# A change to a kernel

A Trainium2 kernel in Tile. Each change is traced through the code before it is run; then its result is given, and at the end why.

## The inputs

From the reference program:

~~~python
D_MODEL = 1024
BATCH = 1
SEQ = 2048
DEPTH = 1
PLE_DIM = 256
D_MIX = D_MODEL
W_GRP = D_MIX // 4
N_HEADS_GRP = 4
HEAD_DIM = W_GRP // N_HEADS_GRP
GMLP_CHUNK = 128
RGLRU_CONV = 4
RGLRU_C = 8.0
HGRN_CHUNK = 64
POOL_WINDOWS = (2, 4, 8, 16)
D_FF = 2816
FFN_CONV = 3
EPS = 1e-6
COLS_A = 2 * W_GRP
COLS_B = 2 * W_GRP
COLS_C = 4 * W_GRP
COLS_D = W_GRP
OFF_B = COLS_A
OFF_C = OFF_B + COLS_B
OFF_D = OFF_C + COLS_C
D_PROJ = OFF_D + COLS_D
kernel_name = "hymba_style_gmlp_rglru_hgrn2_pool_hybrid"
~~~

The reference program's inputs, by name, type and shape:

~~~text
x: float32 [1, 2048, 1024]
p: float32 [1, 1, 2048, 256]
norm1_g: float32 [1, 1024]
w_in: float32 [1, 1024, 2304]
a_ln_g: float32 [1, 256]
a_ln_b: float32 [1, 256]
a_ws: float32 [1, 4, 128, 128]
a_bs: float32 [1, 4, 128]
b_conv_w: float32 [1, 4, 256]
b_conv_b: float32 [1, 256]
b_wa: float32 [1, 4, 64, 64]
b_ba: float32 [1, 256]
b_wx: float32 [1, 4, 64, 64]
b_bx: float32 [1, 256]
b_lam: float32 [1, 256]
c_lb: float32 [1, 256]
c_norm_g: float32 [1, 64]
d_w: float32 [1, 4, 64, 64]
d_scale: float32 [1, 256]
w_out: float32 [1, 1024, 1024]
norm2_g: float32 [1, 1024]
w_up: float32 [1, 1024, 5632]
ffn_conv_w: float32 [1, 3, 5632]
ffn_conv_b: float32 [1, 5632]
w_down: float32 [1, 2816, 1024]
norm3_g: float32 [1, 1024]
w_pe: float32 [1, 256, 1024]
w_pg: float32 [1, 1024, 1024]
final_g: float32 [1024]
~~~

## The kernel

This version passes the check below. Parts that the changes do not touch are left out, as marked.

~~~python
import itertools
from contextlib import ExitStack
from types import SimpleNamespace
import numpy as np
import concourse.bass as bass
import concourse.tile as tile
from concourse import mybir
from concourse.masks import make_identity
from concourse._compat import with_exitstack
F32 = mybir.dt.float32
F32R = mybir.dt.float32r
BF16 = mybir.dt.bfloat16
# ... lines 13 to 16 left out
P = 128
D = 1024
KD = 8
C = 512
NT = 4
FF = 2816
NJ = FF // P
EPS = 1e-6
ZCOL = dict(f0=1280, f1=1408, q0=1024, q1=1152, xb0=512, xb1=640, d0=2048, d1=2176,
            gb0=768, gb1=896, g0=1792, g1=1920, u0=0, u1=128)
ZB = list(ZCOL)
W_Z = {n: i for i, n in enumerate(ZB)}
W_IV = 14
W_OUT = W_IV + 4
W_UP = W_OUT + 8
W_DN = W_UP + 2 * NJ
W_PG = W_DN + NJ
W_PE = W_PG + 8
W_ALL = W_PE + 2
CN = {}
_n = 0
for _name, _w in (("g1", 8), ("g2", 8), ("g3", 8), ("cw", 8), ("cb", 2), ("ba", 2), ("bx", 2), ("lam", 2),
                  ("clb", 2), ("cng", 1), ("ds", 2), ("lg", 2), ("lb", 2), ("fg", 8), ("fw", 132), ("fb", 44)):
# ... lines 40 to 59 stand in the diff
    mhalf = cst.tile([P, 16], F32, tag="mhalf", name="mhalf")
    G.memset(mhalf, -0.5)
    ones = cst.tile([P, P], F32, tag="ones", name="ones")
    V.memset(ones, 1.0)
    onesr = cst.tile([P, P], F32R, tag="onesr", name="onesr")
    V.tensor_copy(onesr, ones)
    def cc(name, i=0, n=1):
        return col[:, CN[name] + i:CN[name] + i + n]
    ctx.enter_context(tc.manual_schedule(engines={nc.tensor.engine}))
    order = []
    for c in range(NCH):
        order += [W_Z[n] for n in ("f0", "f1", "q0", "q1")] + [W_IV + i for i in range(4)]
        order += [W_Z[n] for n in ("xb0", "xb1", "d0")]
# ... lines 73 to 126 stand in the diff
    def w_take(expect):
        wpos[2] += 1
        i, hi, lo = wq.pop(0)
# ... lines 130 to 136 stand in the diff
        S.activation(hi, src, AF.Copy)
        lo = mk(name + "l")
        (eng or G).tensor_tensor(lo, src, hi.bitcast(F32), op=ALU.subtract)
        return hi, lo
    def block_k(ps, w, hT, k, terms=((1, 0), (0, 1), (0, 0))):
        ks = slice(k * P, (k + 1) * P)
        for i, (a, b) in enumerate(terms):
            T.matmul(ps, w[a][:, ks], hT[k][b], start=(k == 0 and i == 0), stop=(k == KD - 1 and i == 2))
    def block(wi, hT):
        wh, wl = w_next(wi)
        ps = pm.tile([P, C], F32, tag="mm", name="mm")
        for k in range(KD):
            block_k(ps, (wh, wl), hT, k)
        return ps
    def moving(acc, wi, act, first, last, tokens=False, ts=slice(0, C)):
        wh, wl = w_next(wi)
        for i in range(4):
            for k in range(2):
                ah, al = (a[:, ts] for a in act[k])
                f, l = first and k == 0, last and k == 1
                sl = slice(i * P, (i + 1) * P)
                if tokens:
                    wsl = slice(k * C, (k + 1) * C)
                    T.matmul(acc[i], al[:, sl], wh[:, wsl], start=f, stop=False)
                    T.matmul(acc[i], ah[:, sl], wl[:, wsl], start=False, stop=False)
                    T.matmul(acc[i], ah[:, sl], wh[:, wsl], start=False, stop=l)
                else:
                    wsl = slice(k * C + i * P, k * C + (i + 1) * P)
                    T.matmul(acc[i][:, ts], wl[:, wsl], ah, start=f, stop=False)
                    T.matmul(acc[i][:, ts], wh[:, wsl], al, start=False, stop=False)
                    T.matmul(acc[i][:, ts], wh[:, wsl], ah, start=False, stop=l)
    def acc4(n=NT):
# ... lines 169 to 177 stand in the diff
            G.tensor_tensor(sq, xb, xb, op=ALU.mult)
        else:
            S.activation(sq, xb, AF.Square)
        if N.n:
            V.tensor_tensor(N.sum, N.sum, sq, op=ALU.add)
        N.n += 1
    def n_split(N, eng=None):
        N.hls = split(N.sum, "ns", eng, N.hl)
    def n_ss(N, whole=False, eng=None):
        nt = N.sums[0].shape[1] // P
        ps = px.tile([P, C], F32, tag="mx", name="mx")
        ms = sm.tile([P, nt], F32, tag="ms", name="ms")
        if N.hls:
            for i, t in enumerate(N.hls):
                T.matmul(ps, onesr, t, start=(i == 0), stop=(i == 1))
            dg = N.tmp().rearrange("p (a b) -> p a b", a=nt)
            V.tensor_tensor(dg, ps.rearrange("p (a b) -> p a b", a=nt),
                            ident.unsqueeze(1).broadcast_to([P, nt, P]), op=ALU.mult)
            V.tensor_reduce(ms, dg, axis=mybir.AxisListType.X, op=ALU.add)
            V.tensor_scalar(ms, ms, 1.0 / D, EPS, op0=ALU.mult, op1=ALU.add)
        else:
            for i in range(nt):
                for t in N.sums:
# ... lines 201 to 208 stand in the diff
            e.tensor_tensor(d, ident.unsqueeze(1).broadcast_to(sh), t.unsqueeze(2).broadcast_to(sh), op=ALU.mult)
            return d.rearrange("p a b -> p (a b)")
# ... lines 211 to 219 stand in the diff
        n = N.d[0][1].shape[1]
        ps = px.tile([P, C], F32, tag="mx", name="mx")[:, :n]
        for i, (o, d) in enumerate(N.d):
            T.matmul(ps, o, d, start=(i == 0), stop=(i == len(N.d) - 1))
        N.rb = ps
        if not psum:
            N.rb = N.rbt()[:, :n]
            S.activation(N.rb, ps, AF.Copy)
    def n_gain(N, xb, gname, k):
        a = N.tmp()
        V.scalar_tensor_tensor(a, xb, cc(gname, k), N.rb, op0=ALU.mult, op1=ALU.mult)
        return a
    def n_out(N, xb, gname, k, hkt=None, eng=None):
        return split(n_gain(N, xb, gname, k), "hT", eng, hkt)
    def gained(ps, g, name):
        hi = hkt(name + "h")
        S.activation(hi, ps, AF.Identity, scale=g)
        lo = hkt(name + "l")
        V.scalar_tensor_tensor(lo, ps, g, hi.bitcast(F32), op0=ALU.mult, op1=ALU.subtract)
# ... lines 239 to 246 stand in the diff
                t = xp.tile([P, 2, C], F32, tag="x", name="x")
                nc.sync.dma_start(t, src[c, :, 2 * i:2 * i + 2])
                xs += [t[:, 0], t[:, 1]]
            return xs
        xs0 = []
        for k in range(KD):
            if k % 2 == 0:
                t = xp.tile([P, 2, C], F32, tag="x", name="x")
            xs0.append(t[:, k % 2])
# ... lines 256 to 280 left out
        mf = xp.tile([P, 7, 64], F32, tag="xo", name="mf", bufs=4)
# ... lines 282 to 286 left out
        def half(name, shape=None, dt=F32):
            return m1.tile(shape or [P, C], dt, tag="half", name=name, bufs=3)
        def hs(h):
            return slice(h * 64, (h + 1) * 64)
        def n_new1(tag="qk"):
            sr = mt("s4", "nl", [P, 2, 16 + C])
            ta = mt("s2", "na", [P, 2, 16 + C])
            tb = mt(tag, "nb")
            tmp = itertools.cycle([ta[:, 0, :C], ta[:, 1, :C], tb[:, 0], tb[:, 1]])
            dg = iter([mt(f"kg{i}", "nd", [P, C], dt=F32R) for i in range(2)])
            hl = iter(())
            if tag == "qk":
                t = mt("xc", "ns", dt=F32R)
                hl = iter([t[:, 0], t[:, 1]])
            return n_new(lambda: sr[:, 0, :C], lambda: sr[:, 1, :C], lambda: next(tmp), lambda dt: next(dg),
                         lambda name: next(hl))
        def c_f(st, fb, ps=None):
# ... lines 304 to 312 left out
        def c_q(st, fb, ps=None):
# ... lines 314 to 320 left out
            for i in range(2):
                sl = slice(i * 256, (i + 1) * 256)
# ... lines 323 to 325 left out
            for i in range(2):
                sl = slice(i * 256, (i + 1) * 256)
# ... lines 328 to 378 left out
        def c_diag(st):
            st.al = sm.tile([P, 16], F32, tag="al", name="al")
# ... lines 381 to 389 left out
                ps = pa.tile([P, 2, 2, P], F32, tag="acc", name="acc")
# ... lines 391 to 394 left out
        def c_kv(st):
            st.s = []
            for i in range(2):
                pkv = pa.tile([P, 2, 2, P], F32, tag="acc", name="acc")
# ... lines 399 to 402 left out
                for n in range(2):
                    cur = sidx[0]
# ... lines 405 to 415 left out
                pso = pa.tile([P, 2, 2, P], F32, tag="acc", name="acc")
# ... lines 417 to 457 left out
        def c_out(st):
            for fb in range(2):
                pst = px.tile([P, C], F32, tag="mx", name="mx")
                for n in range(NT):
                    T.transpose(pst[:, n * P:(n + 1) * P], st.o[n // 2][:, n % 2, fb * P:(fb + 1) * P], ident)
                gs = st.gs[:, fb]
                V.scalar_tensor_tensor(gs, pst, hng, gs, op0=ALU.mult, op1=ALU.mult)
                st.mix[4 + fb] = split(gs, "mx", V)
# ... lines 466 to 531 left out
            return xp.tile([P, C], F32R, tag="xo", name=name, bufs=4)
# ... lines 533 to 556 left out
        def b_gates(st):
            t2 = mt("t2")
            ti = mt("ti")
# ... lines 560 to 565 left out
                ps = pa.tile([P, C], F32, tag="acc", name="acc")
# ... lines 567 to 569 left out
        def b_scan(st):
            t2, ti, xc = st.t2, st.ti, st.xc
# ... lines 572 to 596 left out
        def d_in(st, fb):
# ... lines 598 to 607 left out
            W = 16 + C
            s2 = mt("s2", shape=[P, 2, W])
            s4 = mt("s4", shape=[P, 2, W])
            st.pl = s2[:, :, 16:]
            lo, up = hs(0), hs(1)
# ... lines 613 to 616 left out
            first = half("first", [P, 2, 16]) if st.c == 0 else None
# ... lines 618 to 629 left out
                ps = pa.tile([P, C], F32, tag="acc", name="acc")
                bdmm(ps, 4 + fb, st.ps[fb])
                st.mix[6 + fb] = gained(ps, cc("ds", fb), "mx")
        with tc.manual_schedule(engines={nc.vector.engine, nc.scalar.engine}):
# ... lines 634 to 647 left out
            psf = [pa.tile([P, C], F32, tag="acc", name="acc") for _ in range(2)]
# ... lines 649 to 671 left out
            psq = [pm.tile([P, C], F32, tag="mm", name="mm")]
# ... lines 673 to 682 left out
            h1 = [split(a, "hT", V) for a in a01]
# ... lines 684 to 689 left out
            h1 += [n_out(N, xs0[k], "g1", k, eng=V) for k in (2, 3)]
            h1 += [n_out(N, xs0[k], "g1", k) for k in (4, 5)]
            c_q(st, 0, zs[2])
            scaled(3, psq[1])
            h1 += [n_out(N, xs0[k], "g1", k) for k in (6, 7)]
            c_q(st, 1, zs[3])
            V.tensor_copy(msk, mf)
            for h in range(4):
                G.affine_select(out=ws[:, h, :], in_=ws[:, h, :], pattern=[[1, P]], compare_op=ALU.is_ge, fill=0.0,
                                base=0, channel_multiplier=-1)
        bds = [c1.tile([P, 6 * P], F32R, tag=t, name=t) for t in ("bdh", "bdl")]
        S.activation(bds[0], bdr, AF.Copy)
# ... lines 702 to 712 stand in the diff
            blocks = [lambda kp=kp: iv(st, kp) for kp in range(4)]
            blocks += [lambda: b_conv(st, 0), lambda: b_conv(st, 1), lambda: d_in(st, 0)]
            for i, blk in enumerate(blocks):
                blk()
                if c or i > 1:
                    next(rest)()
# ... lines 719 to 737 left out
            a_sv(st, 0)
            b_scan(st)
            c_g(st, 0)
            a_sv(st, 1)
# ... lines 742 to 974 stand in the diff
                if ti and i == 3:
                    sums.append(t)
                else:
                    V.tensor_tensor(sums[0], sums[0], t, op=ALU.add)
            for i in range(4):
                for k in range(KD):
                    sl = slice(i * P, (i + 1) * P)
# ... lines 982 to 1001 stand in the diff
    x = A(x)[0]
    SEQ = x.shape[0]
    w_in, w_out, w_up, w_down, w_pe, w_pg = (A(t)[0] for t in (w_in, w_out, w_up, w_down, w_pe, w_pg))
    def blk(w, c0):
        return w.reshape(KD, P, -1)[:, :, c0:c0 + P].transpose(1, 0, 2).reshape(P, D)
    def mov(w, kp, c0):
        return w.reshape(-1, P, w.shape[1])[2 * kp:2 * kp + 2, :, c0:c0 + C].transpose(1, 0, 2).reshape(P, D)
    iv = np.concatenate([w_in[:, 1536:1792], w_in[:, 256:512]], axis=1)
    t = [blk(w_in, ZCOL[n]) for n in ZB]
    t += [mov(iv, kp, 0) for kp in range(4)]
    t += [mov(w_out, kp, hf * C) for hf in range(2) for kp in range(4)]
    t += [blk(w_up, j * P + e * FF) for j in range(NJ) for e in range(2)]
    t += [mov(w_down, kp, hf * C) for hf in range(2) for kp in range(NJ // 2)]
    t += [mov(w_pg, kp, hf * C) for hf in range(2) for kp in range(4)]
    t += [mov(w_pe, 0, hf * C) for hf in range(2)]
    wpk = np.stack(t)
# ... lines 1018 to 1038 left out
    for g, w in enumerate((2, 4, 8, 16)):
        invd[64 * (g % 2):64 * (g % 2) + 64, g // 2] = 1.0 / np.minimum(np.arange(1, 17), w).astype(np.float32)
    pT = A(p)[0, 0].reshape(SEQ, 2, P).transpose(2, 1, 0)
    xT = x.T.reshape(KD, P, SEQ // C, C).transpose(2, 1, 0, 3)
    r = dict(x=xT, pT=pT, wpk=wpk, cols=cols, bd=bd, wsT=wsT, bsr=bsr,
             masks=masks, invd=invd)
    return {k: np.ascontiguousarray(v) for k, v in r.items()}
_INS = ["x", "pT", "wpk", "cols", "bd", "wsT", "bsr", "masks", "invd"]
def kernel(**inputs):
# ... lines 1048 to 1054 stand in the diff
        arrays[f"in_{name}_dram"] = a
        args.append(nc.dram_tensor(f"in_{name}_dram", a.shape, mybir.dt.from_np(a.dtype), kind="ExternalInput").ap())
    shape = lay["x"].shape
    o = nc.dram_tensor("out_0_dram", shape, F32, kind="ExternalOutput").ap()
# ... lines 1059 to 1061 left out
    res = np.asarray(r.results[0]["out_0_dram"]).reshape(shape)
    return np.ascontiguousarray(res.transpose(0, 3, 2, 1)).reshape(1, shape[0] * C, D)
~~~

## The check

Each version is built for the chip and then run in the instruction-level simulator with its race detector on. The run must end, and the outputs must be finite and agree with the reference within bounds. A version can fail by a data race, a semaphore race, a deadlock, NaN or inf, wrong values, a read of memory that it has not written, or a refusal by the build. The simulator fills memory that was never written with NaN and refuses most reads of bytes that still belong to an earlier tile. Tile gives a tile its slot at its first write; tiles of one tag take their slots in the order in which the code first writes them, while other ready work may be reordered; a deadlock over slots is found when the kernel is built.

## Change 1, to the kernel above

~~~diff
--- before.py
+++ after.py
@@ -40,20 +40,20 @@
     CN[_name] = _n
     _n += _w
 NCOL = _n
-FFG = (4, 6, 6, 6)
 @with_exitstack
 def trunk(ctx: ExitStack, tc: tile.TileContext, x, pT, wpk, cols, bd, wsT, bsr, masks, invd, out):
     nc = tc.nc
     V, S, G, T = nc.vector, nc.scalar, nc.gpsimd, nc.tensor
     NCH = x.shape[0]
     cst = ctx.enter_context(tc.tile_pool(name="cst", bufs=1))
-    hk = ctx.enter_context(tc.tile_pool(name="hk", bufs=28))
     wp = ctx.enter_context(tc.tile_pool(name="wp", bufs=2))
     sm = ctx.enter_context(tc.tile_pool(name="sm", bufs=2))
     pm = ctx.enter_context(tc.tile_pool(name="pm", bufs=2, space=PSUM))
     pa = ctx.enter_context(tc.tile_pool(name="pa", bufs=4, space=PSUM))
     px = ctx.enter_context(tc.tile_pool(name="px", bufs=2, space=PSUM))
     x1d = tc.dram_tile([NCH, P, KD, C], F32, name="x1d")
+    actd = tc.dram_tile([NCH // 2, NJ, P, 2, C], F32, name="actd")
+    ppd = tc.dram_tile([NCH, KD, P, C], F32, name="ppd")
     col = cst.tile([P, NCOL], F32, tag="col", name="col")
     ident = cst.tile([P, P], F32, tag="ident", name="ident")
     make_identity(nc, ident)
@@ -73,54 +73,82 @@
         order += [W_Z[n] for n in (("d1", "gb0") if c else ("gb0", "d1"))]
         order += [W_Z[n] for n in ("gb1", "g0", "g1", "u0", "u1")]
         order += [W_OUT + hf * 4 + kp for hf in range(2) for kp in (3, 1, 2, 0)]
-    for c in range(NCH):
-        j0 = 0
-        for gi, g in enumerate(FFG):
-            ups = [W_UP + 2 * (j0 + j) + e for j in range(g) for e in range(2)]
-            dns = []
-            if gi:
-                gp = FFG[gi - 1]
-                dns = [W_DN + hf * (NJ // 2) + (j0 - gp) // 2 + kp for hf in range(2) for kp in range(gp // 2)]
-                order += ups[:2] + dns + ups[2:]
-            elif c:
-                order += ups[:4] + [W_PG + i for i in range(4)] + [W_PE] + [W_PG + 4 + i for i in range(4)] + [W_PE + 1] + ups[4:]
-            else:
-                order += ups
-            j0 += g
-        g = FFG[-1]
-        order += [W_DN + hf * (NJ // 2) + (j0 - g) // 2 + kp for hf in range(2) for kp in range(g // 2)]
-    order += [W_PE, W_PE + 1] + [W_PG + i for i in range(4)]
-    wq, wr = [], []
+    for pr in range(NCH // 2):
+        order += [W_PE, W_PE + 1] * 2 + [("u", j) for j in range(NJ)]
+        for th in range(2):
+            order += [W_DN + hf * (NJ // 2) + kp for hf in range(2) for kp in range(NJ // 2)]
+        for th in range(2):
+            order += [W_PG + hf * 4 + kp for hf in range(2) for kp in range(4)]
+    order = order[:-4]
+    wq, wr, hks = [], [], []
     wpos = [0, 0, 0]
+    def w_raw(i, parts=1):
+        raw = wp.tile([P, D], F32, tag="wr", name="wr", bufs=3)
+        w = D // parts
+        for n in range(parts):
+            nc.sync.dma_start(raw[:, n * w:(n + 1) * w], wpk[i, :, n * w:(n + 1) * w])
+        return raw
     def w_load(parts=1):
-        raw = wp.tile([P, D], F32, tag="wr", name="wr", bufs=2)
-        w = D // parts
-        for i in range(parts):
-            nc.sync.dma_start(raw[:, i * w:(i + 1) * w], wpk[order[wpos[0]], :, i * w:(i + 1) * w])
+        e = order[wpos[0]]
+        if isinstance(e, tuple):
+            wr.append([w_raw(W_UP + 2 * e[1] + i) for i in range(2)])
+        else:
+            wr.append(w_raw(e, parts))
         wpos[0] += 1
-        wr.append(raw)
-    def w_split(eng=None, parts=1):
-        raw = wr.pop(0)
-        n = wpos[1]
-        eng = eng or (V if (order[n] >= W_IV or n < 16) and n != 5 else G)
-        hi = wp.tile([P, D], F32R, tag="wh", name="wh", bufs=3)
-        lo = wp.tile([P, D], F32R, tag="wl", name="wl", bufs=3)
+    def w_tile(dt=F32R, name="wh"):
+        return wp.tile([P, D], dt, tag=name, name=name, bufs=4)
+    def w_hl(raw, parts=1, eng=None):
+        hi, lo = w_tile(name="wh"), w_tile(name="wl")
         w = D // parts
         for i in range(parts):
             S.activation(hi[:, i * w:(i + 1) * w], raw[:, i * w:(i + 1) * w], AF.Copy)
         for i in range(parts):
             sl = slice(i * w, (i + 1) * w)
-            eng.tensor_tensor(lo[:, sl], raw[:, sl], hi[:, sl].bitcast(F32), op=ALU.subtract)
-        wq.append((order[wpos[1]], hi, lo))
+            (eng or V).tensor_tensor(lo[:, sl], raw[:, sl], hi[:, sl].bitcast(F32), op=ALU.subtract)
+        return hi, lo
+    def w_up(g, v):
+        H = D // 2
+        a11, a12, a21, a22 = g[:, :H], g[:, H:], v[:, :H], v[:, H:]
+        x1 = w_hl(g)
+        sa = hks[1].tile([P, D], F32, tag="sw", name="sa", bufs=1)
+        s2, s1 = sa[:, :H], sa[:, H:]
+        V.tensor_tensor(s1, a21, a22, op=ALU.add)
+        V.tensor_tensor(s2, s1, a11, op=ALU.subtract)
+        x2 = w_hl(sa)
+        V.tensor_tensor(s2, a12, s2, op=ALU.subtract)
+        V.tensor_tensor(s1, a11, a21, op=ALU.subtract)
+        hl = [hks[1].tile([P, H], F32R, tag=t, name=t, bufs=1) for t in ("w5h", "w5l")]
+        S.activation(hl[0], a22, AF.Copy)
+        V.tensor_tensor(hl[1], a22, hl[0].bitcast(F32), op=ALU.subtract)
+        x3 = w_hl(sa)
+        def part(x, i):
+            return tuple(t[:, i * H:(i + 1) * H] for t in x)
+        return dict(A11=part(x1, 0), A12=part(x1, 1), S2=part(x2, 0), S1=part(x2, 1), S4=part(x3, 0),
+                    S3=part(x3, 1), A22=tuple(hl))
+    def w_split(eng=None, parts=1):
+        raw = wr.pop(0)
+        n = wpos[1]
+        if isinstance(order[n], tuple):
+            wq.append((order[n], w_up(*raw), None))
+        else:
+            eng = eng or (V if (order[n] >= W_IV or n < 16) and n != 5 else G)
+            wq.append((order[n],) + w_hl(raw, parts, eng))
         wpos[1] += 1
     def w_load_to(n):
         while wpos[0] < len(order) and wpos[0] < n:
             w_load()
     def w_ahead(eng=None):
-        while wpos[1] < len(order) and wpos[1] < wpos[2] + 3:
+        def ready():
+            n = wpos[1]
+            if n == len(order):
+                return False
+            u = isinstance(order[n], tuple)
+            return n < wpos[2] + (2 if u else 3) and (not u or len(hks) > 1)
+        while ready():
             w_load_to(wpos[1] + 1)
             w_split(eng)
-        w_load_to(wpos[1] + 2)
+        n = wpos[1]
+        w_load_to(n + (1 if n < len(order) and isinstance(order[n], tuple) else 2))
     def w_next(expect):
         w_ahead()
         return w_take(expect)
@@ -130,7 +158,7 @@
         assert i == expect, (i, expect)
         return hi, lo
     def hkt(name):
-        return hk.tile([P, C], F32R, tag="hk", name=name)
+        return hks[0].tile([P, C], F32R, tag="hk", name=name)
     def split(src, name, eng=None, mk=None):
         mk = mk or hkt
         hi = mk(name + "h")
@@ -169,9 +197,13 @@
         return [pa.tile([P, C], F32, tag="acc", name="acc") for _ in range(n)]
     def acc2():
         return [pm.tile([P, C], F32, tag="mm", name="mm") for _ in range(2)]
+    banks = itertools.cycle((0, 0, 0, 0, 1, 1, 0, 0, 0, 0, 1, 1))
+    def acc6():
+        return [(pm.tile([P, C], F32, tag="mm", name="mm") if next(banks) else
+                 pa.tile([P, C], F32, tag="acc", name="acc")) for _ in range(4)]
     def n_new(nsum, rb, tmp, diag, hl=None):
         t = nsum()
-        return SimpleNamespace(sum=t, sums=[t], hl=hl, hls=None, rbt=rb, tmp=tmp, diag=diag, n=0)
+        return SimpleNamespace(sum=t, sums=[t], hl=hl, hls=None, rbt=rb, tmp=tmp, diag=diag, n=0, rtag="rs", late=False)
     def n_sq(N, xb, pool=False):
         sq = N.tmp() if N.n else N.sum
         if pool:
@@ -201,8 +233,13 @@
                     T.matmul(ps[:, i:i + 1], t[:, i * P:(i + 1) * P], ones[:, 0:1], start=(t is N.sums[0]),
                              stop=(t is N.sums[-1]))
             V.tensor_scalar(ms, ps[:, :nt], 1.0 / D, EPS, op0=ALU.mult, op1=ALU.add)
-        r = sm.tile([P, nt], F32, tag="rs", name="rs")
-        G.tensor_tensor(r, ms, mhalf[:, :nt], op=ALU.pow)
+        N.r = sm.tile([P, nt], F32, tag=N.rtag, name="rs", bufs=NCH if N.rtag == "rx" else 2)
+        G.tensor_tensor(N.r, ms, mhalf[:, :nt], op=ALU.pow)
+        if not N.late:
+            n_diag(N, whole, eng)
+    def n_diag(N, whole=False, eng=None, tag="r"):
+        r = N.r
+        nt = r.shape[1]
         sh = [P, nt, P]
         def diag(t, e, dt):
             d = N.diag(dt)[:, :nt * P].rearrange("p (a b) -> p a b", a=nt)
@@ -211,9 +248,9 @@
         if whole:
             N.d = [(ones, diag(r, V, F32))]
             return
-        rh = sm.tile([P, nt], F32R, tag="rh", name="rh")
+        rh = sm.tile([P, nt], F32R, tag=tag + "h", name="rh")
         V.tensor_copy(rh, r)
-        rl = sm.tile([P, nt], F32, tag="rl", name="rl")
+        rl = sm.tile([P, nt], F32, tag=tag + "l", name="rl")
         V.tensor_tensor(rl, r, rh.bitcast(F32), op=ALU.subtract)
         N.d = [(onesr, diag(rh.bitcast(F32), V, F32R)), (onesr, diag(rl, eng or G, F32R))]
     def n_rb(N, psum=False):
@@ -239,8 +276,10 @@
         return hi, lo
     with ExitStack() as st:
         c1 = st.enter_context(tc.tile_pool(name="c1", bufs=1))
+        hk = st.enter_context(tc.tile_pool(name="hk", bufs=28))
         xp = st.enter_context(tc.tile_pool(name="xp", bufs=4))
         m1 = st.enter_context(tc.tile_pool(name="m1", bufs=1))
+        hks.append(hk)
         def load1(src, c):
             xs = []
             for i in range(4):
@@ -702,11 +741,13 @@
         G.tensor_tensor(bds[1], bdr, bds[0].bitcast(F32), op=ALU.subtract)
         carry = SimpleNamespace(hb=halo_b, hprev=hprev, hd=halo_d)
         sidx = [0]
+        NX = []
         for c in range(NCH):
             if c:
                 st = SimpleNamespace(c=c, h1=h1, mix=[None] * 8, gg=[])
                 for fb in range(2):
                     c_f(st, fb)
+                n_ss(NX[c - 1])
                 for fb in range(2):
                     c_q(st, fb)
             rest = iter([lambda i=i: c_level(st, i) for i in range(7)])
@@ -742,233 +783,295 @@
             c_o(st)
             b_out(st)
             c_g(st, 1)
-            xs = load1(x, c + 1) if c + 1 < NCH else load1(x1d, 0)
-            N = n_new1()
-            for k in range(KD):
-                n_sq(N, xs[k])
-            n_split(N)
+            more = c + 1 < NCH
+            if more:
+                xs = load1(x, c + 1)
+                N = n_new1()
+                for k in range(KD):
+                    n_sq(N, xs[k])
+                n_split(N)
             a_u(st, 0)
             a_u(st, 1)
             c_norm(st)
             h1 = []
-            gn = "g1" if c + 1 < NCH else "g2"
-            steps = [lambda: c_out(st), lambda: n_ss(N), lambda: n_rb(N)]
-            steps += [lambda ks=ks: h1.extend([n_out(N, xs[k], gn, k) for k in ks])
-                      for ks in ((0, 1), (2, 3), (4, 5), (6,), (7,))]
+            steps = [lambda: c_out(st)]
+            if more:
+                steps += [lambda: n_ss(N), lambda: n_rb(N)]
+                steps += [lambda ks=ks: h1.extend([n_out(N, xs[k], "g1", k) for k in ks])
+                          for ks in ((0, 1), (2, 3), (4, 5), (6,), (7,))]
+            NX.append(n_new(lambda: sm.tile([P, C], F32, tag="xsum", name="xsum", bufs=1), None, lambda: half("xsq"), None))
+            NX[c].rtag, NX[c].late = "rx", True
             for hf in range(2):
                 acc = acc4() if hf == 0 else acc2() + acc4(2)
                 for i, kp in enumerate((3, 1, 2, 0)):
                     moving(acc, W_OUT + hf * 4 + kp, st.mix[2 * kp:2 * kp + 2], kp == 3, kp == 0)
-                    steps.pop(0)()
+                    if steps:
+                        steps.pop(0)()
                 for i in range(4):
                     k = hf * 4 + i
                     xo = xp.tile([P, C], F32, tag="xo", name="xo", bufs=4)
                     nc.sync.dma_start(xo, x[c, :, k])
                     V.tensor_tensor(xo, xo, acc[i], op=ALU.add)
                     nc.sync.dma_start(x1d[c, :, k], xo)
-        h2first = h1
+                    n_sq(NX[c], xo)
     with ExitStack() as st:
         c2 = st.enter_context(tc.tile_pool(name="c2", bufs=1, reuse_waits="tile"))
+        hks.append(c2)
+        st.enter_context(tc.manual_schedule(engines={nc.sync.engine}))
+        NP = NCH // 2
         hal = c2.tile([P, 2 * NJ, 2], F32, tag="hal", name="hal")
         G.memset(hal, 0.0)
-        def load2(c):
+        def At(name, shape=(P, 2, C), dt=F32):
+            return c2.tile(list(shape), dt, tag="A", name=name, bufs=5)
+        def Ht(name, shape=(P, 2, C), dt=F32):
+            return c2.tile(list(shape), dt, tag="hx", name=name, bufs=28)
+        def tt(name, dt=F32, tag="t", bufs=5):
+            return c2.tile([P, C], dt, tag=tag, name=name, bufs=bufs)
+        def nd(dt):
+            return tt("nd", dt, "nd", 2)
+        def n_new2():
+            return n_new(lambda: tt("nsum", F32, "ns", 2), lambda: tt("rb", F32, "rb", 3), lambda: tt("nt"), nd,
+                         lambda name: tt(name, F32R))
+        def hl2(src, mk, eng=None, name="h"):
+            hi = mk(name + "h", dt=F32R)
+            S.activation(hi, src, AF.Copy)
+            lo = mk(name + "l", dt=F32R)
+            (eng or V).tensor_tensor(lo, src, hi.bitcast(F32), op=ALU.subtract)
+            return hi, lo
+        def halves(hl):
+            return [tuple(t[:, i] for t in hl) for i in range(2)]
+        def load_p(c, mk):
+            raw = mk("pr")
+            nc.sync.dma_start(raw, pT[:, :, c * C:(c + 1) * C])
+            return halves(hl2(raw, mk, name="p"))
+        def pe_product(c, pt):
+            for hf in range(2):
+                acc = acc6()
+                moving(acc, W_PE + hf, pt, True, True)
+                for i in range(4):
+                    t = tt("pe")
+                    if i % 2:
+                        V.tensor_copy(t, acc[i])
+                    else:
+                        S.activation(t, acc[i], AF.Copy)
+                    nc.sync.dma_start(ppd[c, hf * 4 + i], t)
+        def rb_pair(pr):
+            rbp = c2.tile([P, 2, C], F32, tag="rbp", name="rbp", bufs=1)
+            for i in range(2):
+                N = NX[2 * pr + i]
+                N.diag = nd
+                N.rbt = lambda i=i: rbp[:, i]
+                n_diag(N, False, V, "rx")
+                n_rb(N)
+            return rbp
+        def h2_kb(pr, kb, rbp, ops, mk):
+            rows = []
+            for k in (kb, kb + 4):
+                r = mk("hr")
+                nc.sync.dma_start(r, x1d[2 * pr:2 * pr + 2, :, k].rearrange("c p t -> p c t"))
+                V.scalar_tensor_tensor(r, r, cc("g2", k), rbp, op0=ALU.mult, op1=ALU.mult)
+                rows.append(r)
+            b1, b2 = rows
+            b11 = Ht("b11", dt=F32R)
+            S.activation(b11[:, 0], b1[:, 0], AF.Copy)
+            V.tensor_tensor(b11[:, 1], b1[:, 0], b11[:, 0].bitcast(F32), op=ALU.subtract)
+            ops["B11"].append((b11[:, 0], b11[:, 1]))
+            for n, o in zip(("B21", "B22"), halves(hl2(b2, Ht, V, "b2"))):
+                ops[n].append(o)
+            ta, tb = mk("ta"), mk("tb")
+            V.tensor_tensor(ta[:, 0], b1[:, 1], b1[:, 0], op=ALU.subtract)
+            V.tensor_tensor(ta[:, 1], b2[:, 1], ta[:, 0], op=ALU.subtract)
+            V.tensor_tensor(tb[:, 0], b2[:, 1], b1[:, 1], op=ALU.subtract)
+            V.tensor_tensor(tb[:, 1], b2[:, 0], ta[:, 1], op=ALU.subtract)
+            for n, o in zip(("T1", "T2"), halves(hl2(ta, Ht, V, "ta"))):
+                ops[n].append(o)
+            for n, o in zip(("T3", "T4"), halves(hl2(tb, Ht, G, "tb"))):
+                ops[n].append(o)
+        def new_ops():
+            return {n: [] for n in ("B11", "B21", "B22", "T1", "T2", "T3", "T4")}
+        def prod(ps, w, h, first, last):
+            for kb in range(4):
+                ks = slice(kb * P, (kb + 1) * P)
+                for n, (a, b) in enumerate(((1, 0), (0, 1), (0, 0))):
+                    T.matmul(ps, w[a][:, ks], h[kb][b], start=(first and kb == 0 and n == 0),
+                             stop=(last and kb == 3 and n == 2), skip_group_check=True)
+        def acc1():
+            return pa.tile([P, C], F32, tag="acc", name="acc")
+        def up(pr, j, ops, pend):
+            w = w_next(("u", j))[0]
+            rows = []
+            for e in range(2):
+                rows.append(At("cr", (P, 2 + 2 * C)))
+            cg, cv = rows
+            lt, rt = slice(2, 2 + C), slice(2 + C, 2 + 2 * C)
+            def halo(r, e, after):
+                with tc.issue_after(after.ins):
+                    S.activation(r[:, :2], hal[:, 2 * j + e], AF.Copy)
+            a = pm.tile([P, C], F32, tag="mm", name="mm")
+            prod(a, w["A11"], ops["B11"], True, False)
+            halo(cg, 0, S.activation(cg[:, lt], a, AF.Copy))
+            if pend:
+                pend()
+            b = acc1()
+            prod(b, w["A12"], ops["B21"], True, True)
+            V.tensor_tensor(cg[:, lt], cg[:, lt], b, op=ALU.add)
+            prod(a, w["S2"], ops["T2"], False, False)
+            S.activation(cg[:, rt], a, AF.Copy)
+            e = acc1()
+            prod(e, w["S1"], ops["T1"], True, False)
+            prod(a, w["S3"], ops["T3"], False, True)
+            halo(cv, 1, S.activation(cv[:, lt], a, AF.Copy))
+            V.tensor_tensor(cv[:, rt], cv[:, lt], e, op=ALU.add)
+            c = acc1()
+            prod(c, w["A22"], ops["T4"], True, True)
+            V.tensor_tensor(cv[:, lt], cv[:, lt], c, op=ALU.add)
+            def conv(r, e):
+                ch = j + e * NJ
+                w0, w1, w2 = (cc("fw", t * 44 + ch) for t in range(3))
+                if pr + 1 < NP:
+                    G.tensor_copy(hal[:, 2 * j + e], r[:, 2 * C:])
+                y = At("y", (P, 2 * C))
+                S.activation(y, r[:, 2:], AF.Identity, bias=cc("fb", ch), scale=w2)
+                V.scalar_tensor_tensor(y, r[:, 1:1 + 2 * C], w1, y, op0=ALU.mult, op1=ALU.add)
+                V.scalar_tensor_tensor(y, r[:, 0:2 * C], w0, y, op0=ALU.mult, op1=ALU.add)
+                return y
+            yv = conv(cv, 1)
+            def finish():
+                prod(e, w["S4"], ops["B22"], False, True)
+                V.tensor_tensor(cg[:, rt], cg[:, rt], e, op=ALU.add)
+                yg = conv(cg, 0)
+                S.activation(yg, yg, AF.Gelu_apprx_tanh)
+                V.tensor_tensor(yg, yg, yv, op=ALU.mult)
+                nc.sync.dma_start(actd[pr, j], yg.rearrange("p (a b) -> p a b", a=2))
+            return finish
+        def load_x(pr, th):
             xt = []
             for i in range(4):
-                t = c2.tile([P, 2, C], F32, tag="x2", name="x2", bufs=8)
-                nc.sync.dma_start(t, x1d[c, :, 2 * i:2 * i + 2])
+                t = Ht("x2")
+                nc.sync.dma_start(t, x1d[2 * pr + th, :, 2 * i:2 * i + 2])
                 xt.append(t)
-            return xt, [t[:, e] for t in xt for e in range(2)]
-        def n_new2():
-            def al(tag, name, bufs):
-                return lambda dt=F32: c2.tile([P, C], dt, tag=tag, name=name, bufs=bufs)
-            return n_new(al("nl", "nsum", 4), al("nl", "rb", 4), al("nt", "nt", 4), al("nd", "nd", 2),
-                         lambda name: al("nt", name, 4)(F32R))
-        def hkx(name):
-            return c2.tile([P, C], F32R, tag="hx", name=name, bufs=4)
-        def up(j, h, side=()):
-            ys = []
+            return dict(c=2 * pr + th, xt=xt, xs=[t[:, e] for t in xt for e in range(2)])
+        def act_piece(pr, th, kp):
+            raw = At("ar")
+            nc.sync.dma_start(raw, actd[pr, 2 * kp:2 * kp + 2, :, th].rearrange("j p t -> p j t"))
+            return halves(hl2(raw, At, name="a"))
+        def stream(wi, n, piece, sides, acc=None):
+            acc = acc or acc6()
+            nxt = piece(0)
+            for kp in range(n):
+                cur, nxt = nxt, piece(kp + 1) if kp + 1 < n else None
+                moving(acc, wi + kp, cur, kp == 0, kp == n - 1)
+                for f in sides.get(kp, ()):
+                    f()
+            return acc
+        def down(pr, th, sides):
+            X = SimpleNamespace(N=n_new2())
+            sides[0].setdefault(2, []).append(lambda: X.__dict__.update(load_x(pr, th)))
+            for mh in range(2):
+                acc = stream(W_DN + mh * (NJ // 2), NJ // 2, lambda kp: act_piece(pr, th, kp), sides[mh])
+                for i in range(4):
+                    xv = X.xs[mh * 4 + i]
+                    V.tensor_tensor(xv, xv, acc[i], op=ALU.add)
+                    n_sq(X.N, xv)
+            n_split(X.N, V)
+            return X
+        def h3_piece(X, kp, mk=At):
+            a = At("h3")
             for e in range(2):
-                jj = 2 * j + e
-                ch = j + e * NJ
-                ps = block(W_UP + jj, h)
-                y = c2.tile([P, C], F32, tag="y", name="y", bufs=4)
-                w0, w1, w2 = (cc("fw", t * 44 + ch) for t in range(3))
-                S.activation(y, ps, AF.Identity, bias=cc("fb", ch), scale=w2)
-                V.scalar_tensor_tensor(y[:, 1:], ps[:, :C - 1], w1, y[:, 1:], op0=ALU.mult, op1=ALU.add)
-                V.scalar_tensor_tensor(y[:, 2:], ps[:, :C - 2], w0, y[:, 2:], op0=ALU.mult, op1=ALU.add)
-                V.scalar_tensor_tensor(y[:, 0:2], hal[:, jj], w0, y[:, 0:2], op0=ALU.mult, op1=ALU.add)
-                V.scalar_tensor_tensor(y[:, 0:1], hal[:, jj, 1:2], w1, y[:, 0:1], op0=ALU.mult, op1=ALU.add)
-                V.tensor_copy(hal[:, jj], ps[:, C - 2:])
-                if e < len(side):
-                    side[e]()
-                ys.append(y)
-            S.activation(ys[0], ys[0], AF.Gelu_apprx_tanh)
-            V.tensor_tensor(ys[0], ys[0], ys[1], op=ALU.mult)
-            hi = c2.tile([P, C], F32R, tag="act", name="acth", bufs=14)
-            S.activation(hi, ys[0], AF.Copy)
-            lo = c2.tile([P, C], F32R, tag="act", name="actl", bufs=14)
-            V.tensor_tensor(lo, ys[0], hi.bitcast(F32), op=ALU.subtract)
-            return hi, lo
-        def down(xs, acts, j0, side=(), N=None):
-            g = len(acts)
-            side = list(side)
-            for hf in range(2):
-                acc = acc4()
-                for kp in range(g // 2):
-                    moving(acc, W_DN + hf * (NJ // 2) + j0 // 2 + kp, acts[2 * kp:2 * kp + 2], kp == 0,
-                           kp == g // 2 - 1)
-                    if side:
-                        side.pop(0)()
-                for i in range(4):
-                    xv = xs[hf * 4 + i]
-                    V.tensor_tensor(xv, xv, acc[i], op=ALU.add)
-                    if N is not None:
-                        n_sq(N, xv)
-        def pe_product(hf, pt):
-            acc = acc4()
-            moving(acc, W_PE + hf, pt, True, True)
-            return acc
-        def tail(xs, h3, pt, side=()):
-            side = list(side)
-            N = n_new2()
-            for hf in range(2):
-                acc = acc4()
-                for kp in range(4):
-                    moving(acc, W_PG + hf * 4 + kp, h3[2 * kp:2 * kp + 2], kp == 0, kp == 3)
-                    if side:
-                        side.pop(0)()
-                tg = []
-                for i in range(4):
-                    t = c2.tile([P, C], F32, tag="tg", name="tg", bufs=4)
-                    S.activation(t, acc[i], AF.Tanh, scale=0.5)
-                    tg.append(t)
-                ppe = pe_product(hf, pt)
-                for i in range(4):
-                    xv = xs[hf * 4 + i]
-                    V.scalar_tensor_tensor(tg[i], tg[i], 1.0, ppe[i], op0=ALU.add, op1=ALU.mult)
-                    V.scalar_tensor_tensor(xv, tg[i], 0.5, xv, op0=ALU.mult, op1=ALU.add)
-                    n_sq(N, xv)
-            n_split(N, V)
-            return N
-        def fin(c, N, xt, ks, ts=slice(0, C)):
+                V.scalar_tensor_tensor(a[:, e], X.xs[2 * kp + e], cc("g3", 2 * kp + e), X.N.rb, op0=ALU.mult, op1=ALU.mult)
+            return halves(hl2(a, mk, name="h3"))
+        def gate(xv, t, pe, sq):
+            V.scalar_tensor_tensor(t, t, 1.0, pe, op0=ALU.add, op1=ALU.mult)
+            V.scalar_tensor_tensor(xv, t, 0.5, xv, op0=ALU.mult, op1=ALU.add)
+            sq(xv)
+        def load_pe(X, k):
+            t = tt("pl", F32, "pl", 2)
+            nc.sync.dma_start(t, ppd[X.c, k])
+            return t
+        def gates(X, mh, sides, piece=None):
+            acc = stream(W_PG + mh * 4, 4, piece or (lambda kp: h3_piece(X, kp)), sides)
+            for i in range(4):
+                k = mh * 4 + i
+                t = tt("tg")
+                S.activation(t, acc[i], AF.Tanh, scale=0.5)
+                gate(X.xs[k], t, load_pe(X, k), lambda xv: n_sq(X.NF, xv))
+        def fin(X, N, ks, ts=slice(0, C)):
             for k in ks:
                 for e in range(2):
-                    xv = xt[k][:, e, ts]
+                    xv = X.xt[k][:, e, ts]
                     V.scalar_tensor_tensor(xv, xv, cc("fg", 2 * k + e), N.rb, op0=ALU.mult, op1=ALU.mult)
-                nc.sync.dma_start(out[c, :, 2 * k:2 * k + 2, ts], xt[k][:, :, ts])
-        def load_p(c):
-            res = []
-            for k in range(2):
-                raw = c2.tile([P, C], F32, tag="y", name="pr", bufs=4)
-                nc.sync.dma_start(raw, pT[:, k, c * C:(c + 1) * C])
-                hi = c2.tile([P, C], F32R, tag="ph", name="ph", bufs=4)
-                S.activation(hi, raw, AF.Copy)
-                lo = c2.tile([P, C], F32R, tag="ph", name="pl", bufs=4)
-                V.tensor_tensor(lo, raw, hi.bitcast(F32), op=ALU.subtract)
-                res.append((hi, lo))
-            return res
-        def h3_k(pv, h3, ks):
-            for k in ks:
-                h3.append(n_out(pv.N, pv.xs[k], "g3", k, hkx if k < 2 else hkt))
-        prev = None
-        xt, xs = load2(0)
-        h2 = h2first
-        for c in range(NCH):
-            acts, j0 = None, 0
-            for gi, g in enumerate(FFG):
-                new = []
-                for j in range(g):
-                    side = []
-                    if gi == 0 and prev is not None and j < 2:
-                        if j == 0:
-                            h3 = []
-                            side = [lambda: n_ss(prev.N), lambda: (n_rb(prev.N), h3_k(prev, h3, range(2)))]
-                        else:
-                            side = [lambda: h3_k(prev, h3, range(2, 4)), lambda: h3_k(prev, h3, range(4, 6))]
-                    new.append(up(j0 + j, h2, side))
-                    if j == 0 and acts is not None:
-                        down(xs, acts, j0 - len(acts))
-                    if gi == 0 and prev is not None:
-                        if j == 1:
-                            NF = tail(prev.xs, h3, prev.pt, [lambda: h3_k(prev, h3, range(6, 8))])
-                        if j == 2:
-                            n_ss(NF)
-                        if j == 3:
-                            n_rb(NF)
-                            fin(prev.c, NF, prev.xt, range(4))
-                acts = new
-                j0 += g
-                if gi == 2 and c + 1 < NCH:
-                    nxt, nxs = load2(c + 1)
-                    N2 = n_new2()
-                    for k in range(KD):
-                        n_sq(N2, nxs[k])
-                    n_split(N2)
-            nh2, side = [], []
-            if c + 1 < NCH:
-                n_ss(N2)
-                def h2_k(ks):
-                    for k in ks:
-                        nh2.append(n_out(N2, nxs[k], "g2", k))
-                side = [lambda: None, lambda: n_rb(N2)] + [lambda ks=(2 * i, 2 * i + 1): h2_k(ks) for i in range(4)]
-            pt = load_p(c)
-            N3 = n_new2()
-            down(xs, acts, j0 - len(acts), side, N3)
-            prev = SimpleNamespace(c=c, xt=xt, xs=xs, N=N3, pt=pt)
-            if c + 1 < NCH:
-                xt, xs, h2 = nxt, nxs, nh2
+                nc.sync.dma_start(out[X.c, :, 2 * k:2 * k + 2, ts], X.xt[k][:, :, ts])
+        ops = new_ops()
+        pend = None
+        for pr in range(NP):
+            last = pr + 1 == NP
+            mk = Ht if pr else At
+            if pr == 0:
+                for i in range(2):
+                    pt = load_p(i, Ht)
+                    pe_product(i, pt)
+                    if i == 0:
+                        n_ss(NX[NCH - 1])
+                        rbp = rb_pair(0)
+                for kb in range(4):
+                    h2_kb(pr, kb, rbp, ops, At)
+            else:
+                for kb in (2, 3):
+                    h2_kb(pr, kb, rbp, ops, Ht)
+                for i in range(2):
+                    pt = load_p(2 * pr + i, At)
+                    pe_product(2 * pr + i, pt)
+                    if i == 0:
+                        n_ss(prev.NF)
+                        n_rb(prev.NF)
+                        fin(prev, prev.NF, range(4))
+            for j in range(NJ):
+                pend = up(pr, j, ops, pend)
+            pend()
+            pend = None
+            nops = new_ops()
+            more = not last
+            box = SimpleNamespace(rbp=None)
+            def rb_next():
+                box.rbp = rb_pair(pr + 1)
+            X0 = down(pr, 0, [{2: [rb_next], 5: [lambda: h2_kb(pr + 1, 0, box.rbp, nops, Ht)]} if more else {}, {}])
+            s = {1: [lambda: n_ss(X0.N)], 3: [lambda: n_rb(X0.N)]}
+            if more:
+                s[6] = [lambda: h2_kb(pr + 1, 1, box.rbp, nops, Ht)]
+            X1 = down(pr, 1, [s, {}])
+            X0.NF = n_new2()
+            gates(X0, 0, {1: [lambda: n_ss(X1.N)], 3: [lambda: n_rb(X1.N)]})
+            gates(X0, 1, {})
+            n_split(X0.NF, V)
+            X1.NF = n_new2()
+            s = {1: [lambda: n_ss(X0.NF)], 2: [lambda: (n_rb(X0.NF), fin(X0, X0.NF, range(4)))]}
+            if not last:
+                gates(X1, 0, s)
+                gates(X1, 1, {})
+                n_split(X1.NF, V)
+                prev, ops, rbp = X1, nops, box.rbp
+        X, NF = X1, X1.NF
+        h3, wt = [], []
+        def h3_stay(kp):
+            h3.extend(h3_piece(X, kp, Ht))
+            return h3[-2:]
+        def w_stay(i):
+            raw = w_raw(W_PG + 4 + i)
+            wt.extend(halves(hl2(raw.rearrange("p (a b) -> p a b", a=2), Ht, V, "wt")))
+        for i in range(4):
+            s.setdefault(i, []).append(lambda i=i: w_stay(i))
+        gates(X, 0, s, h3_stay)
         pe = []
-        for _ in range(4):
-            t = c2.tile([P, 2, C], F32, tag="x2", name="pe", bufs=8)
+        for i in range(2):
+            t = Ht("pe")
+            for e in range(2):
+                nc.sync.dma_start(t[:, e], ppd[X.c, 4 + 2 * i + e])
             pe += [t[:, 0], t[:, 1]]
-        xs, N3 = prev.xs, prev.N
-        u3, h3 = [], []
-        for hf in range(2):
-            acc = pe_product(hf, prev.pt)
-            u3 += [gained(xs[k], cc("g3", k), "u3") for k in range(4 * hf, 4 * hf + 4)]
-            for i in range(4):
-                V.tensor_copy(pe[hf * 4 + i], acc[i])
-        n_ss(N3)
-        NF = n_new2()
-        def gate(k, t, ts, sq):
-            xv = xs[k][:, ts]
-            V.scalar_tensor_tensor(t, t, 1.0, pe[k][:, ts], op0=ALU.add, op1=ALU.mult)
-            V.scalar_tensor_tensor(xv, t, 0.5, xv, op0=ALU.mult, op1=ALU.add)
-            sq(xv)
-        def tgt():
-            return c2.tile([P, C], F32, tag="tg", name="tg", bufs=4)
-        wt = []
-        def w_stay(i):
-            raw = wp.tile([P, D], F32, tag="wr", name="wr", bufs=2)
-            nc.sync.dma_start(raw, wpk[W_PG + 4 + i])
-            for k in range(2):
-                n = len(wt)
-                mk = hkw if n < 7 else lambda name: c2.tile([P, C], F32R, tag="y", name=name, bufs=4)
-                wt.append(split(raw[:, k * C:(k + 1) * C], "wt", V if n < 4 else G, mk))
-        def hkw(name):
-            return c2.tile([P, C], F32R, tag="act", name=name, bufs=14)
-        acc = acc4()
-        for kp in range(4):
-            moving(acc, W_PG + kp, u3[2 * kp:2 * kp + 2], kp == 0, kp == 3)
-            if kp == 0:
-                n_rb(N3)
-            h3_k(prev, h3, range(2 * kp, 2 * kp + 2))
-            for i in ((), (0, 1), (2,), (3,))[kp]:
-                w_stay(i)
-        tg = []
-        for i in range(4):
-            tg.append(tgt())
-            V.tensor_tensor(tg[i], acc[i], N3.rb, op=ALU.mult)
-        for i in range(4):
-            S.activation(tg[i], tg[i], AF.Tanh, scale=0.5)
-        for i in range(4):
-            gate(i, tg[i], slice(0, C), lambda xv: n_sq(NF, xv))
         acc = acc2() + acc4(2)
-        NH = []
         for ti in range(2):
             ts = slice(ti * 256, ti * 256 + 256)
             sums = [NF.sum[:, ts]]
-            NH.append(SimpleNamespace(sums=sums, hls=None, rbt=NF.rbt, diag=NF.diag))
+            NT_ = SimpleNamespace(sums=sums, hls=None, rbt=NF.rbt, diag=NF.diag, rtag="rs", late=False)
             def sq(xv):
                 t = NF.tmp()[:, ts]
                 S.activation(t, xv, AF.Square)
@@ -982,20 +1085,22 @@
                     for j, (a, b) in enumerate(((1, 0), (0, 1), (0, 0))):
                         T.matmul(acc[i][:, ts], wt[k][a][:, sl], h3[k][b][:, ts], start=(k == 0 and j == 0),
                                  stop=(k == KD - 1 and j == 2))
-                t = tgt()[:, ts]
+                t = tt("tg")[:, ts]
                 S.activation(t, acc[i][:, ts], AF.Tanh, scale=0.5)
-                gate(4 + i, t, ts, sq)
+                gate(X.xs[4 + i][:, ts], t, pe[i][:, ts], sq)
                 if ti and i == 0:
-                    n_ss(NH[0])
+                    n_ss(N0)
                 if ti and i == 1:
-                    n_rb(NH[0])
-                    fin(prev.c, NH[0], xt, range(2), slice(0, 256))
+                    n_rb(N0)
+                    fin(X, N0, range(2), slice(0, 256))
                 if ti and i == 2:
-                    fin(prev.c, NH[0], xt, range(2, 4), slice(0, 256))
-        N = NH[1]
+                    fin(X, N0, range(2, 4), slice(0, 256))
+            if ti == 0:
+                N0 = NT_
+        N = NT_
         n_ss(N, True)
         n_rb(N, True)
-        fin(prev.c, N, xt, range(4), ts)
+        fin(X, N, range(4), ts)
 def layout(x, p, norm1_g, w_in, a_ln_g, a_ln_b, a_ws, a_bs, b_conv_w, b_conv_b, b_wa, b_ba, b_wx, b_bx, b_lam, c_lb,
            c_norm_g, d_w, d_scale, w_out, norm2_g, w_up, ffn_conv_w, ffn_conv_b, w_down, norm3_g, w_pe, w_pg, final_g):
     A = lambda t: np.asarray(t)
@@ -1048,7 +1153,7 @@
     import concourse.bacc as bacc
     from concourse.bass_utils import run_bass_kernel_spmd
     lay = layout(**inputs)
-    nc = bacc.Bacc("TRN2", target_bir_lowering=False, num_devices=1)
+    nc = bacc.Bacc("TRN2", target_bir_lowering=False, num_devices=1, dynamic_dma_scratch_size=1024)
     arrays, args = {}, []
     for name in _INS:
         a = lay[name]
~~~

### Trace

1. Hunks in order.
- Header: `FFG` goes, `hk` moves into the first ExitStack, DRAM tiles `actd` and `ppd` appear.
- Weights: new `order` with `("u", j)`, `w_raw`, `w_hl`, `w_up`, lookahead rules, `wr` at 3 buffers, `wh`/`wl` at 4.
- `hkt` uses `hks[0]`; `acc6` mixes `pm` and `pa`.
- Norm: `n_ss` keeps `N.r` and may defer `n_diag`; tags `rx`, `rxh`, `rxl`.
- Phase 1: `NX[c]` collects squares of x1 in `xsum`.
- Phase 2: rewritten with `A` (5), `hx` (28), `t` (5), sync in manual order.
- Host: `dynamic_dma_scratch_size=1024`.

2. Is the seven-product algebra right? `w_up`: S1=A21+A22, S2=S1-A11, then S4=A12-S2 and S3=A11-A21 overwrite `sa` after `x2` has copied it. `h2_kb`: T1=B12-B11, T2=B22-T1, T3=B22-B12, and `tb[:, 1]` = B21-T2. In `up`, `a` holds A11·B11, then adds S2·T2, then S3·T3. Gate left is P1+A12·B21. Gate right is P1+P6 plus `e` = S1·T1+S4·B22. Value left is U3+A22·(B21-T2). Value right is U3+S1·T1. All four equal the ordinary block product; the sign of T4 is absorbed by `op=ALU.add`.

3. PSUM groups: `a` starts once (`first and kb == 0 and n == 0`) and is copied out mid-group, then continues with start False. `e` is read into `cv[:, rt]` and resumed in `finish`. The Trainium skill's PSUM page allows a synchronised read within a group, and the bits stay set until the next first flag in that bank. Each tile owns its bank, so no other start clears them. Does `e` get shadowed? `for e in range(2)` ends before `e = acc1()`, and `halo` and `conv` take their own parameter.

4. Convolution: `y` at t reads `r[2+t]`, `r[1+t]`, `r[t]` with w2, w1, w0. Columns 0:2 come from `hal`, zeroed by `G.memset` for pair 0 and filled from `r[:, 2 * C:]` for pair 1, index 2j+e both ways. Every byte of `r` is written before `conv`.

5. Weight slots. `w_next(u_k)` also splits u_{k+1}. With four `wh` slots, u_k has three; x1(k+1) takes the slot that x3(k-1) leaves, or the spare. x3(k-1) is last used by `prod(e, w["S4"]...)`, run by `pend()` just after A11(k). A11(k) needs only x1(k), which already has a slot. x2(k+1) waits for A12(k), x3(k+1) for S1(k). No circle. `sw` with one buffer waits on the previous split, and `w5h`/`w5l` with one buffer on A22(k), which is earlier on PE.

6. Sync is in program order, so can a raw load block what frees it? At `w_next(u_k)` u_{k+2} is loaded: its second raw waits for `w_up` of k+1 to finish with its first raw, hence for A12(k), which is ahead of S1(k) on PE. The store of yg(k-1) follows it. Does S1(k) need that store? Tag `A` order is cg, yg(k-1), cv, yv. At cg(2) the live tiles are at most cg1, cv1, yv1, yg0, leaving one. yg1 takes cv1's slot once yv1 is done. cv2 can take cg1's slot. S1(k) needs only the first copy into cg(k). It moves.

7. Last trips: `w_next(u20)` splits u21 and DN0 and loads DN1, DN2, which wait for the raws that `w_up(u21)` reads, hence A12(20) and A22(20). `w_next(u21)` loads DN3, waiting for DN0's split, hence S4(20) after A11(21). All are on PE ahead of any use of the later stores. At W_PE to u0, the four W_PE entries ahead of u0 and the bound `n < wpos[2] + (2 if u else 3)` keep `w_up` out of phase 1; u1's second raw waits for u0's split, whose slots come from earlier W_PE products.

8. Tag `hx`. Pair 0: 7 tiles times 4 kb = 28, exactly the slots, raws going to `A`; the p tiles before them are freed by `pe_product`. Pair 0 down: X0 4, X1 4, two kb 14, transients 4 = 26. Pair 1 start: X1 4 + 14 + 7 = 25; kb 3 takes two raws and b11 = 28, and `b2h` waits. Is its release behind it? `fin(prev, ...)` frees X1; it needs W_PE matmuls and `n_ss(prev.NF)`, none using `hx`. Both kb 3 loads already have slots, so sync passes, and PE reaches `up` only later. ScalarE and VectorE are not manual here, so other ready work passes the waiting split. Closed.

9. Other tags. A stream holds hi, lo of two pieces plus a raw: 5 of `A`; raw3 waits on lo2, which waits on `moving(0)`. `t`: two held split tiles leave three for `pe`, drained by earlier stores. `xsum` with one buffer: `n_ss(NX[c - 1])` precedes the next `n_sq`. `rx` has NCH=4 buffers, so all four r survive until `rb_pair`. The tail's `hx`: X1 4, h3 8, wt 8, pe 2, X0 up to 4 = 26.

10. Tail: `order[:-4]` drops the PG weights that `w_stay` loads itself, `W_PG + 4 + i`; `wt[k]` and `h3[k]` grow in k order. `N0` is set after ti=0 and used in ti=1. `pe[i]` reads `ppd[X.c, 4 + 2 * i + e]`, stored by `pe_product`. `actd` is read as rows 2kp, 2kp+1, matching the down layout.

11. Space in bytes, phase 2. c2: A 5·4128=20640, hx 114688, t 10240, nd 4096, ns 4096, rb 6144, rbp 4096, pl 4096, sw 4096, w5 4096, hal 352: 176640. wp: 12288+32768=45056. cst: 960+512+64+512+512=2560. sm visible, xsum included: about 2700. Sum about 226950. The skill's 224 KiB is 229376; less 1024 is 228352, about 1.4 KB spare. Hidden `sm` tiles are unseen but small in kind. Phase 1 adds 12288+2048+about 256=14592 against 15360 freed from scratch. It fits.

12. Operand rules: GpSimd gets only SBUF (`tb` subtraction, `hal` copy). Every `hl2` result is F32R, written by copy or subtract. VectorE takes one PSUM input per instruction in the additions. `pe` copies alternate VectorE and ScalarE on different banks.

13. Weighing: no fault followed to an end. The riskiest new access is the overcommitted `hx` tag at kb 3 of pair 1, closed by `fin(prev, prev.NF, range(4))`, which needs no `hx` slot. The narrow space margin and the unseen small tiles stay as risk. The forecast is that the version passes.

Verdict before the run: it passes the check (chance of passing: 77 in 100).

### Result

The version deadlocked.

~~~text
DeadlockException: Deadlock detected!
Tile tbl_12143 (needed by I-12144, InstTensorTensor from kernel.py::839) is waiting for a slot of tag 'hx' of pool 'c2' (bufs=28); all of that tag's slots are held by b11_10682, b11_12097, b11_12124, b11_9753, b2h_10685, b2h_12100, b2h_12127, b2h_9756, b2l_10687, b2l_12102, b2l_12129, b2l_9758, tah_10695, tah_12110, tah_12137, tah_9766, tal_10697, tal_12112, tal_12139, tal_9768, tb_12132, tbh_10699, tbh_12114, tbh_12141, tbh_9770, tbl_10701, tbl_12116, tbl_9772.
Tile w5h_12402 (needed by I-12404, InstActivation from kernel.py::121) is waiting for a slot of tag 'w5h' (without tag= or offset=, a tile's tag is its name) of pool 'c2' (bufs=1); all of that tag's slots are held by w5h_12341.
Tile wr_12525 (needed by I-12526, InstDMACopy from kernel.py::89) is waiting for a slot of tag 'wr' (without tag= or offset=, a tile's tag is its name) of pool 'wp' (bufs=3); all of that tag's slots are held by wr_12351, wr_12410, wr_12412.
Tile wh_12504 (needed by I-12506, InstActivation from kernel.py::104) is waiting for a slot of tag 'wh' (without tag= or offset=, a tile's tag is its name) of pool 'wp' (bufs=4); all of that tag's slots are held by wh_12345, wh_12389, wh_12396, wh_12406.
If the tiles on a line above must be live at the same time, raise bufs= for their tag or give some of them another tag.
  line 1164, in kernel: with tile.TileContext(nc) as tc:
~~~

## Trying a fix

The first line of the message is the root. Its 28 holders of `hx` are four each of b11, b2h, b2l, tah, tal and tbh, three tbl, and tb_12132. They belong to the four `h2_kb` blocks of pair 1; no x2 is left, so X1 is already released. Seven result tiles per block make 28 alone, but kb 3 also takes its raw `tb` from `Ht`. `hl2(tb, Ht, G, "tb")` still reads that raw when tbl_12143 asks for slot 29, and the results stay until `up`. The waits for w5h, wr and wh follow from the stalled `up` products. The line at fault is `h2_kb(pr, kb, rbp, ops, Ht)`. The raws need another tag; `A` serves pair 0 already and costs no space.

~~~diff
--- before.py
+++ after.py
@@ -1018,5 +1018,5 @@
             else:
                 for kb in (2, 3):
-                    h2_kb(pr, kb, rbp, ops, Ht)
+                    h2_kb(pr, kb, rbp, ops, At)
                 for i in range(2):
                     pt = load_p(2 * pr + i, At)
~~~

With the raws of kb 2 and 3 in `A`, `hx` peaks at the 28 results. Until `fin` frees X1, kb 3 may hold `ta` and `tb` in `A`; `pr` and its two p tiles then make exactly five, so `pe_product` and `fin` can run. The two row loads need slots that earlier gate products free. No bytes are added. The tight `A` count and later stages hidden by this deadlock remain the risk; passing is more likely than not. Chance of passing: 76 in 100.

The patched version gave wrong values.

~~~text
output 0 (1, 2048, 1024): relative error 7.534e-02 (under 2e-2 is asked for); farthest at (0, 0, 719): 68.69538116455078 for 19.977550506591797
~~~

### A second try, on top of the first

The deadlock over `hx` is gone; wrong values that it hid now show. `stream` in `gates(X, 0, ...)` reads h3 from `X.xs`, and the loop after it lets `gate` overwrite `X.xs[0]` to `X.xs[3]`. `gates(X, 1, ...)` then calls `h3_piece` again for kp 0 and 1, which now scales the gated x, with the row factors of the ungated one. The former `tail` took one `h3`, built once, for both halves. Column 719 is k = 5, in the second half, and token 0 lies in a chunk that takes this path; only the last chunk keeps its pieces, through `h3_stay`. Pieces 2 and 3 read `xs[4]` to `xs[7]`, still ungated then. A repair has to keep pieces 0 and 1, four tiles; `hx` has room, while `A` has only five slots.

~~~diff
--- before.py
+++ after.py
@@ -966,5 +966,5 @@
             return acc
         def down(pr, th, sides):
-            X = SimpleNamespace(N=n_new2())
+            X = SimpleNamespace(N=n_new2(), h3=[])
             sides[0].setdefault(2, []).append(lambda: X.__dict__.update(load_x(pr, th)))
             for mh in range(2):
@@ -990,5 +990,12 @@
             return t
         def gates(X, mh, sides, piece=None):
-            acc = stream(W_PG + mh * 4, 4, piece or (lambda kp: h3_piece(X, kp)), sides)
+            def keep(kp):
+                if mh and kp < 2:
+                    return X.h3.pop(0)
+                if mh or kp > 1:
+                    return h3_piece(X, kp)
+                X.h3.append(h3_piece(X, kp, Ht))
+                return X.h3[-1]
+            acc = stream(W_PG + mh * 4, 4, piece or keep, sides)
             for i in range(4):
                 k = mh * 4 + i
~~~

Both halves now multiply the same h3. During the gates `hx` holds X0 4, X1 4, two kb blocks 14 and four kept tiles: 26 of 28. The kept tiles of X0 end with the second half's first two products, before those of X1 are needed, and likewise before kb 2 of pair 1 and before the tail's 26. Tag `A` is used less and no bytes are added. A second numeric slip could hide behind this one, but the algebra and indices recount cleanly. Chance of passing: 85 in 100.

The patched version passed the check.

The run confirms both patches together: the build orders all tiles and the outputs agree, though the patched version was not run on a chip. It cures both faults and adds no undue order. It gives up no part of the change; four h3 tiles stay longer in `hx`. Moving kb 2's scratch along with kb 3's was not tested apart. The forecast's 26 of 28 holds for pair 0; the last pair has no next kb blocks.

## Why change 1 failed

The slot rule of the check decides the deadlock: a tile takes its slot at its first write, and `hl2` writes `lo` while `src` must still be live. Before the change the scratch of h2 came from tag `nt`, or for the first chunk from the tiles of `n_new1`, and only the results from `hk`, so the two never competed.

The wrong values have another rule. Tile orders accesses as the code writes them, so a later read of a tile updated in place gets the updated value. Such a read is ordered and written, so neither the race detector nor the NaN fill reports it; only the comparison does. The former code was safe because `tail` took an `h3` list filled before `gate`-like updates of `xs`.

On a chip. The build stops while the instructions are being ordered, so no program exists and nothing reaches a chip.

The trace in hindsight. Step 8 went wrong. It stopped at "kb 3 takes two raws and b11 = 28, and `b2h` waits", asked only whether `fin(prev, ...)` would free X1, and wrote "Closed". The count after that release was never made, although the same step had noted for pair 0 "exactly the slots, raws going to `A`". Setting that beside the `Ht` passed for kb 2 and 3 showed the deadlock before any run.

Step 13 repeated the error by resting the verdict on `fin`. Step 8's remark that ready work passes the waiting split does not help, since no other work frees a slot held for `up`.

The second fault was in no step. Step 2 checked the product algebra and step 10 the tail, but none followed `X.xs` from `gates(X0, 0, ...)` into `gates(X0, 1, {})`. Listing the readers of `X.xs` after `gate` shows that `h3_piece` reads it again. The patched version keeps the pieces that are read before the update.

To carry over. When kept operands and their scratch share one tag, count the peak at the last split, after all older tiles are released, including the source tile that the split is still reading. If the kept tiles alone equal `bufs`, the scratch still live at the last split must come from another tag, or `bufs` must be raised where space allows. When a change recomputes a value that was once stored, check that nothing has overwritten its inputs in between.
